# A change to a kernel

A Trainium2 kernel in Tile for eight cores. Each change is traced through the code before it is run; then its result is given, and at the end why.

## The inputs

From the reference program:

~~~python
D_MODEL = 1024
BATCH = 1
SEQ = 128
DEPTH = 2
DEC_BATCH = 1
DEC_SEQ = 512
PAST_LEN = 128
GRID_W = 64
SC_WIDTH = D_MODEL // 2
SC_KERNEL = 3
N_HEADS = 8
QK_DIM = 64
V_DIM = 2 * QK_DIM
ATTN_WIDTH = N_HEADS * V_DIM
CF_WIDTH = D_MODEL // 2
CF_KERNEL = 31
D_FF = 4 * D_MODEL
N_BRANCH = 3
Q_BLOCK = 128
ROPE_BASE = 10000.0
EPS = 1e-6
IN_SIZES = (SC_WIDTH, SC_WIDTH, SC_WIDTH,
            N_HEADS * 2 * QK_DIM, N_HEADS * 2 * QK_DIM, ATTN_WIDTH,
            2 * CF_WIDTH, D_MODEL, D_MODEL, D_MODEL)
IN_COLS = 3 * SC_WIDTH + 2 * N_HEADS * 2 * QK_DIM + ATTN_WIDTH + 2 * CF_WIDTH + N_BRANCH * D_MODEL
kernel_name = "hybrid_diff_flow_gated_branches_step"
_drawn_inputs = setup_float32
def setup_float32(seed: int = 0) -> dict:
    key = jax.random.key(0)
    ks = jax.random.split(key, 40)
    def nrm(i, shape, scale):
        return jax.random.normal(ks[i], shape, jnp.float32) * scale
    def gain(i, shape):
        return 1.0 + 0.05 * jax.random.normal(ks[i], shape, jnp.float32)
    D, L = D_MODEL, DEPTH
    return {
        "x_prompt": nrm(0, (BATCH, SEQ, D), 1.0),
        "x_sample": nrm(1, (DEC_BATCH, DEC_SEQ, D), 1.0),
        "cache_k": nrm(2, (DEC_BATCH, L, PAST_LEN, N_HEADS, 2, QK_DIM), 1.0),
        "cache_v": nrm(3, (DEC_BATCH, L, PAST_LEN, N_HEADS, V_DIM), 1.0),
        "c": nrm(4, (DEC_BATCH, D), 1.0),
        "c_ctx": nrm(5, (D,), 1.0),
        "w_mod": nrm(6, (L, D, 6 * D), 0.5 * D ** -0.5),
        "b_mod": nrm(7, (L, 6 * D), 0.02),
        "g_pre_mix": gain(8, (L, D)),
        "g_post_mix": gain(9, (L, D)),
        "g_pre_mlp": gain(10, (L, D)),
        "g_post_mlp": gain(11, (L, D)),
        "w_in": nrm(12, (L, D, IN_COLS), D ** -0.5),
        "sc_conv_w": nrm(13, (L, SC_KERNEL, SC_WIDTH), SC_KERNEL ** -0.5),
        "sc_w_out": nrm(14, (L, SC_WIDTH, D), SC_WIDTH ** -0.5),
        "lam_q1": nrm(15, (L, QK_DIM), 0.1),
        "lam_k1": nrm(16, (L, QK_DIM), 0.1),
        "lam_q2": nrm(17, (L, QK_DIM), 0.1),
        "lam_k2": nrm(18, (L, QK_DIM), 0.1),
        "subln_g": gain(19, (L, V_DIM)),
        "attn_w_out": nrm(20, (L, ATTN_WIDTH, D), ATTN_WIDTH ** -0.5),
        "cf_conv_w": nrm(21, (L, CF_KERNEL, CF_WIDTH), CF_KERNEL ** -0.5),
        "cf_conv_b": nrm(22, (L, CF_WIDTH), 0.02),
        "cf_ln_g": gain(23, (L, CF_WIDTH)),
        "cf_ln_b": nrm(24, (L, CF_WIDTH), 0.02),
        "cf_w_out": nrm(25, (L, CF_WIDTH, D), CF_WIDTH ** -0.5),
        "cf_b_out": nrm(26, (L, D), 0.02),
        "w_o": nrm(27, (L, D, D), D ** -0.5),
        "w_ff1": nrm(28, (L, D, D_FF), D ** -0.5),
        "w_ff2": nrm(29, (L, D_FF, D), D_FF ** -0.5),
    }
def setup_float32(seed=0):
    import zlib
    import numpy as np
    out = dict(_drawn_inputs(seed))
    spreads = {}
    factors = {'g_post_mlp': 3.016,
     'lam_q1': 7.766,
     'lam_k1': 8.0,
     'lam_q2': 26.003,
     'lam_k2': 6.938,
     'subln_g': 24.623,
     'cf_conv_b': 8.0,
     'cf_ln_g': 27.529,
     'cf_ln_b': 64.0,
     'cf_b_out': 47.271,
     'g_post_mix': 2.789}
    for name, (base, spread) in spreads.items():
        noise = np.random.default_rng([zlib.crc32(name.encode()), seed]).standard_normal(out[name].shape)
        drawn = base * np.exp(spread * noise) if base else spread * noise
        out[name] = __import__('jax').numpy.asarray(drawn.astype(out[name].dtype))
    for name, factor in factors.items():
        out[name] = (out[name] * factor).astype(out[name].dtype)
    return out
def setup_inputs():
    return {k: jnp.asarray(v).astype(jnp.bfloat16) for k, v in setup_float32(0).items()}
~~~

## The kernel

This version passes the check below. Parts that the changes do not touch are left out, as marked.

~~~python
import contextlib
import math
import ml_dtypes
import numpy as np
import concourse.bass as bass
from concourse import mybir
BF = mybir.dt.bfloat16
F32 = mybir.dt.float32
ACT = mybir.ActivationFunctionType
ALU = mybir.AluOpType
AX = mybir.AxisListType
ENG = mybir.EngineType
GROUPS = [list(range(8))]
EPS = 1e-6
def input_shard_spec():
    return {}
def _tables():
    pos = np.arange(512)
    row, col = pos // 64, pos % 64
    inv = 10000.0 ** (-np.arange(16, dtype=np.float64) / 16)
    cos = np.zeros((128, 512), np.float32)
    sin = np.zeros((128, 512), np.float32)
# ... lines 23 to 30 left out
    ident = np.eye(128, dtype=np.float32)
# ... lines 32 to 34 left out
def kernel(tc, ins, outs):
    with contextlib.ExitStack() as ctx:
        _body(tc, ins, outs, ctx)
def _body(tc, ins, outs, ctx):
# ... lines 39 to 44 left out
    ap_ = ctx.enter_context(tc.sbuf_pool(name="acts", bufs=1))
    sp = ctx.enter_context(tc.sbuf_pool(name="small", bufs=4))
# ... lines 47 to 49 left out
    def bank(b, name, dtype=F32):
        return pP.tile([128, 512 if dtype == F32 else 1024], dtype, name=name, tag=f"b{b}{dtype}", offset=2048 * b)
    def bank2(b, name):
        return pP.tile([128, 1024], F32, name=name, tag=f"bb{b}", offset=2048 * b)
    turn = {"f": 0, "n": 0}
    def psF(name, dtype=F32):
        if turn["n"] == 1:
            return bank(6, name, dtype)
        ring = (6, 7) if turn["n"] == 0 else (6, 0, 1, 2)
        turn["f"] = (turn["f"] + 1) % len(ring)
        return bank(ring[turn["f"]], name, dtype)
    def pair(b, name):
        return [bank(b, name), bank(b + 1, name)]
    def mm(out, lhsT, rhs, start, stop):
        return nc.tensor.matmul(out, lhsT=lhsT, rhs=rhs, start=start, stop=stop)
    def half(t, h):
        return t[h][:, 0:320].rearrange("p (d t) -> p d t", t=80)
    def after(dma, inst):
        tc.add_manual_dep(dma.ins, inst.ins.name, mybir.DependencyInfo(mybir.DependencyClass.Sync, mybir.DependencyReason.DATA), reason="pace the loads")
    cst = cp.tile([128, 1472], BF, name="cst")
    nc.sync.dma_start(out=cst[:, 0:448], in_=table[:, 0:448])
    ident, ident2, blk, perm = cst[:, 0:128], cst[:, 128:192], cst[:, 192:320], cst[:, 320:448]
    cosT, sinT = cst[:, 448:960], cst[:, 960:1472]
    vec = cp.tile([80, 128], BF, name="vec")
# ... lines 74 to 76 left out
    xo = ap_.tile([80, 1024], BF, name="xo")
    nc.sync.dma_start(out=xo[0:64, :], in_=ins["x_sample"][0][bass.ds(pid * 64, 64), :])
    nc.sync.dma_start(out=xo[64:80, :], in_=ins["x_prompt"][0][bass.ds(pid * 16, 16), :])
    wmA = wp_.tile([128, 8, 256], BF, name="wmA", tag="wattn")
    nc.sync.dma_start(out=wmA[:], in_=wm[0].rearrange("(k p) c -> p k c", p=128)[:, :, bass.ds(pid * 256, 256)])
    bm = cp.tile([96, 128], BF, name="bm")
# ... lines 83 to 85 left out
    lamv = cp.tile([1, 4, 128], BF, name="lamv")
    for i, n in enumerate(("lam_q1", "lam_k1", "lam_q2", "lam_k2")):
        g.dma_start(out=lamv[0:1, i, :], in_=ins[n].rearrange("(a l) d -> a (l d)", a=1))
    W = {}
    def kp(w):
        return w.rearrange("(k p) c -> p k c", p=128)
    def small_loads():
        for c0 in (0, 64):
            nc.sync.dma_start(out=sv[0:62, c0:c0 + 64], in_=ins["cf_conv_w"].rearrange("l t c -> (l t) c")[:, bass.ds(pid * 64, 64)])
            nc.sync.dma_start(out=sv[62:68, c0:c0 + 64], in_=ins["sc_conv_w"].rearrange("l t c -> (l t) c")[:, bass.ds(pid * 64, 64)])
            nc.sync.dma_start(out=sv[68:70, c0:c0 + 64], in_=ins["cf_conv_b"][:, bass.ds(pid * 64, 64)])
            nc.sync.dma_start(out=sv[70:86, c0:c0 + 64], in_=ins["cf_ln_g"].rearrange("l (r c) -> (l r) c", c=64))
            nc.sync.dma_start(out=sv[86:102, c0:c0 + 64], in_=ins["cf_ln_b"].rearrange("l (r c) -> (l r) c", c=64))
        nc.sync.dma_start(out=sv[102:104, :], in_=ins["subln_g"][:, :])
        nc.sync.dma_start(out=cfb[0:1, :, :], in_=ins["cf_b_out"].rearrange("(a l) d -> a l d", a=1))
        nc.sync.dma_start(out=cst[:, 448:1472], in_=table[:, 448:1472])
    def load_win(l, between=None):
        wi = kp(ins["w_in"][l])
        qkv = wp_.tile([128, 8, 3, 128], BF, name="wqkv")
        r = []
        for j, o in enumerate((1536, 2560, 3584)):
            r.append(nc.sync.dma_start(out=qkv[:, :, j, :], in_=wi[:, :, bass.ds(pid * 128 + o, 128)]))
            if j == 2 and between is not None:
                between()
        ct = wp_.tile([128, 8, 5, 64], BF, name="wct")
        for slot, off in ((3, 1024), (4, 5120), (1, 512), (2, 4608), (0, 0)):
            r.append(nc.sync.dma_start(out=ct[:, :, slot, :], in_=wi[:, :, bass.ds(pid * 64 + off, 64)]))
        gt = wp_.tile([128, 8, 384], BF, name="wgt")
        for i in range(3):
            r.append(nc.sync.dma_start(out=gt[:, :, i * 128:i * 128 + 128], in_=wi[:, :, bass.ds(pid * 128 + 5632 + i * 1024, 128)]))
        W["qkv"], W["ct"], W["gt"] = qkv, ct, gt
        return r
    def load_cache(l):
        ck = wp_.tile([128, 128], BF, name="ck")
        r = [nc.sync.dma_start(out=ck[:], in_=ins["cache_k"][0, l].rearrange("t h c d -> t (h c d)")[:, bass.ds(pid * 128, 128)])]
        vall = wp_.tile([128, 5, 128], BF, name="vall")
        r.append(nc.sync.dma_start(out=vall[:, 0, :], in_=ins["cache_v"][0, l].rearrange("t h e -> t (h e)")[:, bass.ds(pid * 128, 128)]))
        W["ck"], W["vall"] = ck, vall
        return r
    def load_mid(l):
        aw = wp_.tile([128, 8, 1024], BF, name="wattn")
        sc = wp_.tile([128, 4, 1024], BF, name="wsc")
        cf = wp_.tile([128, 4, 1024], BF, name="wcf")
        wo = wp_.tile([128, 8, 1024], BF, name="wo")
        r = [nc.sync.dma_start(out=aw[:], in_=kp(ins["attn_w_out"][l])),
             nc.sync.dma_start(out=sc[:], in_=kp(ins["sc_w_out"][l])),
             nc.sync.dma_start(out=cf[:], in_=kp(ins["cf_w_out"][l])),
             nc.sync.dma_start(out=wo[:], in_=kp(ins["w_o"][l]))]
        W["aw"], W["sc"], W["cf"], W["wo"] = aw, sc, cf, wo
        return r
    def load_ff(l):
        f1 = wp_.tile([128, 8, 512], BF, name="wff1")
        f2 = wp_.tile([128, 4, 1024], BF, name="wff2")
        r = [nc.sync.dma_start(out=f1[:], in_=kp(ins["w_ff1"][l])[:, :, bass.ds(pid * 512, 512)]),
             nc.sync.dma_start(out=f2[:], in_=kp(ins["w_ff2"][l][bass.ds(pid * 512, 512), :]))]
        W["f1"], W["f2"] = f1, f2
        return r
    def const(name, shape, val, dt=F32):
        t = cp.tile(shape, dt, name=name)
        v.memset(t[:], val)
        return t
    ones = const("ones", [128, 128], 1.0, BF)
    n1024 = const("n1024", [128, 1], 1.0 / 1024, BF)
    n512b = const("n512b", [128, 2], 0.0, BF)
    v.memset(n512b[0:64, 0:1], 1.0 / 512)
    v.memset(n512b[64:128, 1:2], 1.0 / 512)
    mhalf = const("mhalf", [128, 2], -0.5)
    ones32 = const("ones32", [128, 128], 1.0)
    warm_src = const("warm_src", [128, 512], 0.0, BF)
    cfs = cp.tile([128, 544], BF, name="cfs")
    cfp = cp.tile([128, 160], BF, name="cfp")
    scs = cp.tile([128, 516], BF, name="scs")
    scp = cp.tile([128, 132], BF, name="scp")
    sv = cp.tile([104, 128], BF, name="sv")
    cfb = cp.tile([128, 2, 1024], BF, name="cfb")
    for t in (cfs, cfp, scs, scp, sv, cfb):
        v.memset(t[:], 0.0)
    def warm(n, cols=512):
        t = psF("warm")
        for _ in range(n):
            mm(t[:, 0:cols], ones[:], warm_src[:, 0:cols], True, True)
    dum = sp.tile([128, 1], F32, name="dum")
    s.activation(dum[:], mhalf[:, 0:1], ACT.Tanh)
    pv = psF("pv", BF)
    nc.tensor.transpose(pv[:, 0:16], vec[0:16, :], ident[0:16, 0:16])
    cv = cp.tile([128, 16], F32, name="cv")
    v.tensor_copy(cv[:], pv[:, 0:16])
    cth = cp.tile([128, 16], F32, name="cth")
    s.activation(cth[:], cv[:], ACT.Tanh, scale=0.5)
    cT = cp.tile([128, 2, 8], BF, name="cT")
    csil = cp.tile([128, 16], F32, name="csil")
    v.scalar_tensor_tensor(csil[:], cth[:], 1.0, cv[:], ALU.add, ALU.mult)
    v.tensor_scalar(cT[:].rearrange("p a k -> p (a k)"), csil[:], 0.5, None, ALU.mult)
    def mod_mm(pm, w, t, t_out):
        for k in range(8):
            mm(pm[:, t_out * 2:t_out * 2 + 2], w[:, k, t * 128:t * 128 + 128], cT[:, :, k], k == 0, k == 7)
    def send(stream, ops, kind):
        res = []
        with tc.collective(replica_groups=GROUPS, shared_outs=[o for o, _, _ in ops], sems=len(ops), stream=stream) as cc:
            incs = []
            for i, (o, a, pat) in enumerate(ops):
                incs.append(cc.remote_dma_broadcast_einops(o, a, remote_sem=cc.sems[i], **{kind: pat}))
            for i, (o, a, pat) in enumerate(ops):
                res.append(cc.wait_inc(cc.sems[i], incs[i], acquire=[o]))
        return res
    xres = ap_.tile([128, 8, 80], F32, name="xres")
    for hf in range(2):
        pt = psF("pxr", BF)
        for k in range(4):
            nc.tensor.transpose(pt[:, k * 80:k * 80 + 80], xo[:, (hf * 4 + k) * 128:(hf * 4 + k) * 128 + 128], ident[0:80, 0:80])
        v.tensor_copy(xres[:, hf * 4:hf * 4 + 4, :].rearrange("p k t -> p (k t)"), pt[:, 0:320])
    pv = psF("pv2", BF)
    nc.tensor.transpose(pv[:, 0:80], vec[:], ident[0:80, 0:80])
    vT = cp.tile([128, 80], F32, name="vT")
    v.tensor_copy(vT[:], pv[:, 0:80])
    pm = psF("pmA")
    for t in range(2):
        mod_mm(pm, wmA, t, t)
    mownA = ap_.tile([128, 4], F32, name="mownA")
    mown_i = v.tensor_copy(mownA[:], pm[:, 0:4])
    pb = psF("pb", BF)
    nc.tensor.transpose(pb[:, 0:96], bm[:], ident[0:96, 0:96])
    bT = cp.tile([128, 2, 48], F32, name="bT")
    v.tensor_copy(bT[:].rearrange("p l k -> p (l k)"), pb[:, 0:96])
    mallA = ap_.tile([128, 8, 4], F32, name="mallA")
    send("m", [(mallA[:], mownA[:], "R p f -> S p R f")], "repeat")
    sqt = ap_.tile([128, 8, 80], BF, name="sqt")
    def stat_mm(pr, k0, k1):
        for k in range(k0, k1):
            mm(pr[0:80, 0:1], sqt[:, k, :], n1024[:], k == 0, k == 7)
    def rstd_a(pr, eps):
        va = sp.tile([80, 1], F32, name="va")
        v.tensor_scalar(va[:], pr[0:80, 0:1], eps, None, ALU.add)
        return va
    def rstd_b(pr, va):
        rs = sp.tile([80, 1], BF, name="rs")
        g.tensor_tensor(rs[:], va[:], mhalf[0:80, 0:1], ALU.pow)
        mm(pr[:, 128:208], rs[:].broadcast_to([80, 128]), ident[0:80, 0:80], True, True)
        rb = sp.tile([128, 80], BF, name="rb")
        s.activation(rb[:], pr[:, 128:208], ACT.Copy)
        return rb
    def bc(rb):
        return rb[:].unsqueeze(1).broadcast_to([128, 4, 80])
    def post_norm_add(pt, gain, eps, ready=None, out=None):
        pg = ap_.tile([128, 8, 80], BF, name="pg")
        pr = psF("pr")
        for h in range(2):
            if ready is not None:
                ready(h)
            hs = slice(h * 4, h * 4 + 4)
            s.activation(sqt[:, hs], half(pt, h), ACT.Square)
            stat_mm(pr, h * 4, h * 4 + 4)
        for h in range(2):
            hs = slice(h * 4, h * 4 + 4)
            if h == 1:
                va = rstd_a(pr, eps)
                warm(2)
            v.tensor_tensor(pg[:, hs], half(pt, h), gain[:, hs], ALU.mult)
        rb = rstd_b(pr, va)
        warm(3)
        for h in range(2):
            hs = slice(h * 4, h * 4 + 4)
            v.tensor_tensor(pg[:, hs], pg[:, hs], bc(rb), ALU.mult)
        for h in range(2):
            hs = slice(h * 4, h * 4 + 4)
            v.tensor_tensor((xres if out is None else out)[:, hs], xres[:, hs], pg[:, hs], ALU.add)
    def pre_norm(S, H):
        pr = psF("pr2")
        xS = ap_.tile([128, 8, 80], BF, name="xS")
        for h in range(2):
            hs = slice(h * 4, h * 4 + 4)
            s.activation(sqt[:, hs], xres[:, hs], ACT.Square)
            stat_mm(pr, h * 4, h * 4 + 4)
        rb = None
        if S is not None:
            for h in range(2):
                hs = slice(h * 4, h * 4 + 4)
                v.tensor_tensor(xS[:, hs], xres[:, hs], S[:, hs], ALU.mult)
        va = rstd_a(pr, EPS)
        if S is not None:
            warm(2)
        rb = rstd_b(pr, va)
        if S is not None:
            warm(6)
        return rb, xS
    def pre_out(rb, xS, H):
        out = []
        for h in range(2):
            hs = slice(h * 4, h * 4 + 4)
            ho = ap_.tile([128, 4, 80], BF, name="hown", tag=f"hown{h}")
            v.tensor_tensor(xS[:, hs], xS[:, hs], bc(rb), ALU.mult)
            i = v.tensor_tensor(ho[:], xS[:, hs], H[:, hs], ALU.add)
            out += [ho[:, 0:2, :], ho[:, 2:4, :]]
        return out, i
    def gather_h(hown, tag):
        hh = [ap_.tile([128, 2, 8, 2, 80], BF, name=f"{tag}{i}") for i in range(2)]
        send("h", [(hh[i // 2][:, i % 2], hown[i], "R p k j -> S p R k j") for i in range(4)], "repeat")
        return lambda k: hh[k // 4][:, (k % 4) // 2, :, k % 2, :]
    rb0, xS0 = pre_norm(None, None)
    MOD = [cp.tile([128, 48, 2], F32, name=f"mod{l}") for l in range(2)]
    DER = [cp.tile([128, 4, 8, 2], F32, name=f"der{l}") for l in range(2)]
    def bias_mod(eng, l, a, b, src):
        eng.tensor_tensor(MOD[l][:, a:b, :].rearrange("p (r t) c -> p r t c", r=8), src,
                          bT[:, l, a:b].rearrange("p (r t) -> p r t", r=8).unsqueeze(3).broadcast_to([128, 8, (b - a) // 8, 2]), ALU.add)
    def derive(eng, l, i):
        b, add = ((1, 1.0), (2, 0.0), (4, 1.0), (5, 0.0))[i]
        gv = vT[:, 16 + i * 16 + l * 8:16 + i * 16 + l * 8 + 8].unsqueeze(2).broadcast_to([128, 8, 2])
        eng.scalar_tensor_tensor(DER[l][:, i, :, :], MOD[l][:, b * 8:b * 8 + 8, :], add, gv, ALU.add, ALU.mult)
    EXP = {}
    def expand(eng, l, n, dep=None):
        m, d = MOD[l], DER[l]
        src = {"S1": d[:, 0], "G1": d[:, 1], "S2": d[:, 2], "G2": d[:, 3], "H1": m[:, 0:8], "H2": m[:, 24:32]}[n]
        t = ap_.tile([128, 8, 80], BF, name=f"x{n}", tag=f"x{n}")
        for j0, j1, c in ((0, 64, 0), (64, 80, 1)):
            o, a = t[:, :, j0:j1], src[:, :, c:c + 1].broadcast_to([128, 8, j1 - j0])
            i = eng.tensor_copy(o, a)
            if dep is not None:
                after(i, dep)
        EXP[n] = t
    bias_mod(v, 0, 0, 16, mallA[:].rearrange("p r (t c) -> p r t c", c=2))
    derive(v, 0, 0)
    expand(v, 0, "S1")
    expand(g, 0, "H1")
    for h in range(2):
        hs = slice(h * 4, h * 4 + 4)
        v.tensor_tensor(xS0[:, hs], xres[:, hs], EXP["S1"][:, hs], ALU.mult)
    hown, hown_i = pre_out(rb0, xS0, EXP["H1"])
    hh = gather_h(hown, "h")
    first_loads = load_win(0, lambda: small_loads())
    first_loads += load_cache(0)
# ... lines 316 to 320 left out
    for i, (pool, tag) in enumerate(((ap_, "h20"), (ap_, "h21"), (wp_, "kva0"), (wp_, "kva1"), (wp_, "wmx"))):
        t = pool.tile([128, 8, 256], BF, name=f"wmB{i}", tag=tag)
        off = pid * 512 + 2048 + i * 256 if i < 2 else pid * 768 + (i - 2) * 256
        after(nc.sync.dma_start(out=t[:], in_=kp(wm[0 if i < 2 else 1])[:, :, bass.ds(off, 256)]), hown_i)
        wmB.append(t)
    mid_loads = load_mid(0)
    CW, SW, LNG, LNB, SUBG, CVB = [], [], [], [], [], []
    nlam = cp.tile([128, 2], F32, name="nlam")
    svT = cp.tile([128, 104], F32, name="svT")
    def setup_layer(l, dep=None):
        def dp(i):
            if dep is not None:
                after(i, dep)
        wpt = cp.tile([128, 32], BF, name=f"wpt{l}")
        dp(g.memset(wpt[:], 0.0))
        dp(g.tensor_scalar(wpt[64:128, 1:32], svT[64:128, l * 31:l * 31 + 31], 0.5, None, ALU.mult))
        dp(g.tensor_scalar(wpt[0:64, 0:31], svT[0:64, l * 31:l * 31 + 31], 0.5, None, ALU.mult))
        cw = cp.tile([128, 32, 64], BF, name=f"cw{l}")
        dp(g.tensor_tensor(cw[:], ident2.unsqueeze(1).broadcast_to([128, 32, 64]), wpt[:].unsqueeze(2).broadcast_to([128, 32, 64]), ALU.mult))
        CW.append(cw)
        sw = cp.tile([128, 2, 2, 64], BF, name=f"sw{l}")
        dp(g.memset(sw[:], 0.0))
        b0 = 62 + l * 3
        for (rows, i, b, tap) in ((64, 0, 0, 0), (0, 1, 0, 1), (64, 1, 0, 2), (0, 0, 1, 0), (64, 0, 1, 1), (0, 1, 1, 2)):
            dp(g.tensor_scalar(sw[rows:rows + 64, i, b, :], ident2[rows:rows + 64, :], svT[rows:rows + 64, b0 + tap:b0 + tap + 1], None, ALU.mult))
        SW.append(sw)
        CVB.append(svT[:, 68 + l:69 + l])
        lg = cp.tile([128, 2, 8], F32, name=f"lg{l}")
        dp(g.tensor_scalar(lg[:, 0, :], svT[:, 70 + l * 8:78 + l * 8], 0.5, None, ALU.mult))
        dp(g.tensor_scalar(lg[:, 1, :], svT[:, 86 + l * 8:94 + l * 8], 0.5, None, ALU.mult))
        LNG.append(lg[:, 0, :])
        LNB.append(lg[:, 1, :])
        sg = cp.tile([128, 1], F32, name=f"sg{l}")
        dp(g.tensor_scalar(sg[:], svT[:, 102 + l:103 + l], 1.0 - (0.8 - 0.6 * math.exp(-0.3 * l)), None, ALU.mult))
        SUBG.append(sg)
    def setup_lam():
        lpr = cp.tile([1, 2, 2, 64], F32, name="lpr")
        for i in range(2):
            v.tensor_tensor(lpr[0:1, i].rearrange("p l d -> p (l d)"), lamv[0:1, 2 * i, :], lamv[0:1, 2 * i + 1, :], ALU.mult)
        lsm = cp.tile([1, 4], F32, name="lsm")
        v.tensor_reduce(lsm[:], lpr[:].rearrange("p i l d -> p (i l) d"), AX.X, ALU.add)
        lex = cp.tile([1, 4], F32, name="lex")
        s.activation(lex[:], lsm[:], ACT.Exp)
        lng_ = cp.tile([1, 2], F32, name="lneg")
        v.tensor_tensor(lng_[:], lex[0:1, 2:4], lex[0:1, 0:2], ALU.subtract)
        for l in range(2):
            v.tensor_scalar(lng_[0:1, l:l + 1], lng_[0:1, l:l + 1], -(0.8 - 0.6 * math.exp(-0.3 * l)), None, ALU.add)
        pl = psF("pl")
        mm(pl[:, 0:2], ones32[0:1, :], lng_[:], True, True)
        v.tensor_copy(nlam[:], pl[:, 0:2])
    def setup_vectors():
        pv2 = psF("pv3", BF)
        nc.tensor.transpose(pv2[:, 0:104], sv[:], ident[0:104, 0:104])
        v.tensor_copy(svT[:], pv2[:, 0:104])
    kvout = [ap_.tile([128, 2, 128], BF, name=f"kvout{l}") for l in range(2)]
    kva = [None, None]
    for l in range(2):
        qkv, ct, gt, vall, ck = W["qkv"], W["ct"], W["gt"], W["vall"], W["ck"]
        sndY = ap_.tile([128, 8, 80], BF, name="sndY")
        sndO = ap_.tile([128, 8, 80], BF, name="sndO")
        sndG = [ap_.tile([128, 8, 80], BF, name=f"sndG{i}") for i in range(3)]
        rcvY = ap_.tile([128, 8, 80], BF, name="rcvY")
        rcvO = ap_.tile([128, 8, 80], BF, name="rcvO")
        rcvG = [ap_.tile([128, 8, 80], BF, name=f"rcvG{i}") for i in range(3)]
        def pmm(dst, lhs, k, smp):
            j0, j1 = (0, 64) if smp else (64, 80)
            return mm(dst.rearrange("p (r j) -> p r j", r=8), lhs, hh(k)[:, :, j0:j1], k == 0, k == 7)
        pq = [pair(2 * j, n) for j, n in enumerate(("pq", "pk", "pvv"))]
        def qkv_part(j, k0, k1):
            for k in range(k0, k1):
                i = pmm(pq[j][0][:, 0:512], qkv[:, k, j, :], k, True)
            for k in range(k0, k1):
                pmm(pq[j][1][:, 0:128], qkv[:, k, j, :], k, False)
            return i
        for j in range(3):
            qkv_part(j, 0, 2)
        qT = ap_.tile([128, 640], BF, name="qT")
        kT = ap_.tile([128, 768], BF, name="kT")
        raw = [ap_.tile([128, 512], BF, name=f"raw{j}") for j in range(2)]
        rdst = ((qT, 0, 512, 0.125), (kT, 128, 640, 1.0))
        def rope_a(j):
            dst, so, po, sc = rdst[j]
            s.activation(raw[j][:], pq[j][0][:, 0:512], ACT.Copy, scale=sc)
            s.activation(dst[:, po:po + 128], pq[j][1][:, 0:128], ACT.Copy, scale=sc)
        def rope_b(j):
            dst, so, po, sc = rdst[j]
            pw = psF("pw")
            mm(pw[:, 0:512], perm, raw[j][:], True, True)
            t1 = ap_.tile([128, 512], BF, name="rt1")
            t2 = ap_.tile([128, 512], BF, name="rt2")
            v.tensor_tensor(t1[:], raw[j][:], cosT, ALU.mult)
            v.tensor_tensor(t2[:], pw[:, 0:512], sinT, ALU.mult)
            v.tensor_tensor(dst[:, so:so + 512], t1[:], t2[:], ALU.add)
        if l == 0:
            setup_lam()
        last_qkv = qkv_part(0, 2, 8)
        rope_a(0)
        qkv_part(1, 2, 8)
        rope_a(1)
        rope_b(0)
        qkv_part(2, 2, 8)
        if l == 0:
            setup_vectors()
            setup_layer(0)
        vT_ = ap_.tile([128, 640], BF, name="vTs")
        s.activation(vT_[:, 0:512], pq[2][0][:, 0:512], ACT.Copy)
        s.activation(vT_[:, 512:640], pq[2][1][:, 0:128], ACT.Copy)
        rope_b(1)
        if l == 1:
            mid_loads = load_mid(1)
            for d in mid_loads[:3]:
                after(d, last_qkv)
            for n in ("G1", "S2", "H2", "G2"):
                expand(g, 1, n, last_qkv)
        xt = ap_.tile([128, 640], BF, name="xt")
        bgs = ap_.tile([128, 8, 40], BF, name="bgs")
        def fill_gen():
            w4 = lambda k: ct[:, k, 3:5, :].rearrange("p a c -> p (a c)")
            w2 = lambda k: ct[:, k, 1:3, :].rearrange("p a c -> p (a c)")
            for (smp, a, b, fs, sc_) in ((True, 0, 512, cfs, scs), (False, 512, 640, cfp, scp)):
                n = b - a
                step = 2 if smp else 8
                pt = psF("pxz")
                for k in range(8):
                    pmm(pt[:, 0:n], w4(k), k, smp)
                    if k % step == step - 1 and k < 7:
                        yield
                s.activation(xt[64:128, a:b], pt[64:128, 0:n], ACT.Tanh, scale=0.5)
                s.activation(xt[0:64, a:b], pt[0:64, 0:n], ACT.Copy)
                yield
                pt1 = psF("pca") if smp or not turn["n"] else bank(5, "pca")
                for k in range(8):
                    pmm(pt1[:, 0:n], w2(k), k, smp)
                    if k % step == step - 1 and k < 7:
                        yield
                v.scalar_tensor_tensor(fs[64:128, 15:15 + n], xt[64:128, a:b], 1.0, pt1[64:128, 0:n], ALU.add, ALU.mult)
                v.tensor_tensor(sc_[0:64, 1:1 + n], xt[0:64, a:b], pt1[0:64, 0:n], ALU.mult)
                v.tensor_copy(fs[0:64, 14:14 + n], fs[64:128, 15:15 + n])
                g.tensor_copy(sc_[64:128, 0:n], sc_[0:64, 1:1 + n])
                yield
            pb_ = psF("pbg")
            for k in range(8):
                for b in range(2):
                    mm(pb_[b * 64:b * 64 + 64, 0:320].rearrange("p (r j) -> p r j", r=8), ct[:, k, 0, :],
                       hh(k).rearrange("p r (j two) -> p r j two", two=2)[:, :, :, 1 - b], k == 0, k == 7)
                if k % 2 == 1 and k < 7:
                    yield
            s.activation(bgs[:].rearrange("p r j -> p (r j)"), pb_[:, 0:320], ACT.Copy)
            yield
            pcv = psF("pcv")
# ... lines 471 to 490 left out
            if l == 0:
# ... lines 492 to 496 left out
                mownB = ap_.tile([128, 20], F32, name="mownB")
                after(mid_loads[3], v.tensor_copy(mownB[:], pm[:, 0:20]))
                mallB = ap_.tile([128, 8, 20], F32, name="mallB")
# ... lines 500 to 511 left out
            for t in (1, 0, 2):
                for hf in range(2):
                    pg = psF("pg")
                    for k in range(8):
                        mm(pg[:, 0:320].rearrange("p (r j) -> p r j", j=80), gt[:, k, t * 128:t * 128 + 128], hh(k)[:, hf * 4:hf * 4 + 4, :], k == 0, k == 7)
                        if k == 3:
                            yield
                    i = s.activation(sndG[t][:, hf * 4:hf * 4 + 4, :], pg[:, 0:320].rearrange("p (r j) -> p r j", j=80), ACT.Sigmoid)
                    state["gate"] = i
                    if hf:
# ... lines 522 to 525 left out
        def fill(n):
            for _ in range(n):
                if next(fg, "end") == "end":
                    return False
            return True
        fill(4)
        pt = bank(4, "pvt", BF)
        for i in range(5):
            nc.tensor.transpose(pt[:, i * 128:i * 128 + 128], vT_[:, i * 128:i * 128 + 128], ident)
        nc.tensor.transpose(pt[:, 640:768], kT[:, 640:768], ident)
        nc.tensor.transpose(pt[:, 768:896], ck[:], ident)
        v.tensor_copy(kT[:, 0:128], pt[:, 768:896])
        v.tensor_copy(vall[:, 1:5, :].rearrange("p a e -> p (a e)"), pt[:, 0:512])
        s.activation(kvout[l][:, 1, :], pt[:, 512:640], ACT.Copy)
        s.activation(kvout[l][:, 0, :], pt[:, 640:768], ACT.Copy)
        PB = {}
        aT = ap_.tile([128, 5, 4, 128], BF, name="aT", tag="five")
        aTp = ap_.tile([128, 128], BF, name="aTp")
        on = ap_.tile([128, 5, 128], BF, name="on")
        exD = {}
        def scores(i, c):
            tiles = []
            if True:
                r0 = c * 64
                t = bank2(2 * c, "pS")
                if i < 4:
                    q0 = i * 128
                    mm(t[:, 0:512], qT[r0:r0 + 64, q0:q0 + 128], kT[r0:r0 + 64, 0:512], True, True)
                    mm(t[:, 512:640], qT[r0:r0 + 64, q0:q0 + 128], kT[r0:r0 + 64, 512:640], True, True)
                else:
                    mm(t[:, 0:128], qT[r0:r0 + 64, 512:640], kT[r0:r0 + 64, 640:768], True, True)
                nk = 640 if i < 4 else 128
                nm = sp.tile([128, 1], F32, name="nm")
                v.tensor_reduce(nm[:], t[:, 0:nk], AX.X, ALU.max, negate=True)
                tiles.append((t, nm, nk))
            return tiles
        def expo(i, c, tiles):
            t, nm, nk = tiles[c]
            e = ap_.tile([128, 640], BF, name="ex", tag=f"ex{i % 2}{c}")
            sm = sp.tile([128, 1], F32, name="sm")
            s.activation(e[:, 0:nk], t[:, 0:nk], ACT.Exp, bias=nm[:], accum_out=sm[:])
            exD[i, c] = (e, sm)
        def scale(i, c):
            e, sm = exD[i, c]
            rc = sp.tile([128, 1], F32, name="rc")
            v.reciprocal(rc[:], sm[:])
            d = sp.tile([128, 128], BF, name="dg")
            if c == 0:
                v.tensor_scalar(d[:], ident, rc[:], None, ALU.mult)
            else:
                v.tensor_scalar(d[:], ident, rc[:], nlam[:, l:l + 1], ALU.mult, ALU.mult)
            exD[i, c] = (e, d)
        def combine(i):
# ... lines 579 to 591 left out
        PO = {}
        def avmm(i):
# ... lines 594 to 600 left out
            osq = sp.tile([128, 128], BF, name="osq")
            oss = sp.tile([128, 1], F32, name="oss")
            s.activation(osq[:], po, ACT.Square, accum_out=oss[:])
            oms = sp.tile([128, 1], F32, name="oms")
            v.tensor_scalar(oms[:], oss[:], 1.0 / 128, EPS, ALU.mult, ALU.add)
            ors = sp.tile([128, 1], F32, name="ors")
            g.tensor_tensor(ors[:], oms[:], mhalf[:, 0:1], ALU.pow)
            return po, ors
        def o_scale(i, po, ors):
            v.tensor_scalar(on[:, i, :], po, ors[:], None, ALU.mult)
        def o_out(i):
            pot = PO[i][:, 128:192].bitcast(BF)
            nc.tensor.transpose(pot, on[:, i, :], ident)
            if i < 4:
                v.tensor_scalar(sndO[:, 2 * i:2 * i + 2, 0:64], pot.rearrange("p (r j) -> p r j", r=2), SUBG[l][:], None, ALU.mult)
            else:
                v.tensor_scalar(sndO[:, :, 64:80], pot.rearrange("p (r j) -> p r j", r=8), SUBG[l][:], None, ALU.mult)
        zr, yr = rcvY[:, :, 0:40], rcvY[:, :, 40:80]
        zc = ap_.tile([128, 8, 40], F32, name="zc")
        zq = ap_.tile([128, 8, 40], BF, name="zq")
        yp = ap_.tile([128, 4, 80], BF, name="yp")
        zp = ap_.tile([128, 4, 80], BF, name="zp")
        zt = ap_.tile([128, 8, 40], BF, name="zt")
        def packed(t, par, b):
            return t[par * 64:par * 64 + 64, :, :].rearrange("p r (j two) -> p r j two", two=2)[:, :, :, 1 - b]
        def unpacked(t, par, b):
            return t[b * 64:b * 64 + 64].rearrange("p (r q) j -> p r q j", q=2)[:, :, par, :]
        def ln1():
            pz = state["pz"] = bank(3, "pz")
            for r in range(8):
                mm(pz[:, 0:40], blk, rcvY[:, r, 0:40], r == 0, r == 7)
            v.tensor_tensor(zc[:], zr, pz[:, 0:40].unsqueeze(1).broadcast_to([128, 8, 40]), ALU.subtract)
            s.activation(zq[:], zc[:], ACT.Square)
            for par in range(2):
                for b in range(2):
                    g.tensor_copy(packed(yp, par, b), unpacked(yr, par, b))
        def ln2():
# ... lines 638 to 640 left out
            zva = sp.tile([40, 2], F32, name="zva")
            v.tensor_scalar(zva[:], pz[0:40, 64:66], EPS, None, ALU.add)
            zrs = state["zrs"] = sp.tile([40, 2], BF, name="zrs")
# ... lines 644 to 649 left out
        def ln3():
            pz, zrs = state["pz"], state["zrs"]
            for b in range(2):
                mm(pz[b * 64:b * 64 + 64, 128:168], zrs[:, b:b + 1].broadcast_to([40, 64]), ident[0:40, 0:40], True, True)
            v.tensor_tensor(zc[:], zc[:], pz[:, 128:168].unsqueeze(1).broadcast_to([128, 8, 40]), ALU.mult)
            v.tensor_tensor(zc[:], zc[:], LNG[l].unsqueeze(2).broadcast_to([128, 8, 40]), ALU.mult)
            v.tensor_tensor(zc[:], zc[:], LNB[l].unsqueeze(2).broadcast_to([128, 8, 40]), ALU.add)
        def ln4():
            s.activation(zt[:], zc[:], ACT.Tanh)
            for par in range(2):
                for b in range(2):
                    v.scalar_tensor_tensor(packed(zp, par, b), unpacked(zt, par, b), 1.0, unpacked(zc, par, b), ALU.add, ALU.mult)
# ... lines 662 to 665 left out
        for n in range(7):
# ... lines 667 to 678 left out
            if n == 4:
                s.activation(dum[:], mhalf[:, 0:1], ACT.Sigmoid)
                turn["n"] = 2
            if n < 6:
# ... lines 683 to 697 left out
        ln2()
        fill(1)
        ln3()
        fill(2)
        ln4()
        while fill(1):
            pass
        for d in load_ff(l):
            after(d, state["gate"])
        aw, sc, cf, wo = W["aw"], W["sc"], W["cf"], W["wo"]
        ya, yb, yc = pair(0, "ya"), pair(2, "yb"), pair(4, "yc")
        mt = ap_.tile([128, 3, 8, 80], BF, name="mt")
        def gate(gi, y, h):
            hs = slice(h * 4, h * 4 + 4)
            if gi == 2:
                v.tensor_tensor(mt[:, gi, hs], rcvG[gi][:, hs, :], half(y, h), ALU.mult)
            else:
                s.activation(mt[:, gi, hs], half(y, h), ACT.Copy)
                v.tensor_tensor(mt[:, gi, hs], rcvG[gi][:, hs, :], mt[:, gi, hs], ALU.mult)
        for d in range(8):
            for k in range(8):
                first_b = mm(half(yb, d // 4)[:, d % 4, :], aw[:, k, d * 128:d * 128 + 128], rcvO[:, k, :], k == 0, k == 7)
        for d in range(8):
            for k in range(4):
                mm(half(ya, d // 4)[:, d % 4, :], sc[:, k, d * 128:d * 128 + 128], yp[:, k, :], k == 0, k == 3)
        for h in range(2):
            gate(1, yb, h)
        for h in range(2):
            gate(0, ya, h)
            hs = slice(h * 4, h * 4 + 4)
            v.tensor_tensor(mt[:, 1, hs], mt[:, 1, hs], mt[:, 0, hs], ALU.add)
        for d in range(8):
            mm(half(yc, d // 4)[:, d % 4, :], cfb[:, l, d * 128:d * 128 + 128], ones[:, 0:80], True, False)
            for k in range(4):
                mm(half(yc, d // 4)[:, d % 4, :], cf[:, k, d * 128:d * 128 + 128], zp[:, k, :], False, k == 3)
            if d % 4 == 3:
                h = d // 4
                hs = slice(h * 4, h * 4 + 4)
                gate(2, yc, h)
                v.tensor_tensor(mt[:, 2, hs], mt[:, 2, hs], mt[:, 1, hs], ALU.add)
        pw = pair(2, "pwo")
        for kk in range(2):
            for d in range(8):
                for k in range(kk * 4, kk * 4 + 4):
                    mm(half(pw, d // 4)[:, d % 4, :], wo[:, k, d * 128:d * 128 + 128], mt[:, 2, k, :], k == 0 and d % 4 == 0, k == 7 and d % 4 == 3)
        post_norm_add(pw, EXP["G1"], EPS)
        rb, xS = pre_norm(EXP["S2"], EXP["H2"])
        hown, _ = pre_out(rb, xS, EXP["H2"])
        h2a = gather_h(hown, "h2")
        kva[l] = wp_.tile([128, 8, 2, 128], BF, name=f"kva{l}")
        send("k", [(kva[l][:], kvout[l][:], "R p f e -> S p R f e")], "repeat")
        nc.sync.dma_start(out=nck[0, l].rearrange("t h c d -> t h (c d)"), in_=kva[l][:, :, 0, :])
        nc.sync.dma_start(out=ncv[0, l], in_=kva[l][:, :, 1, :])
        f1, f2 = W["f1"], W["f2"]
        ft = ap_.tile([128, 4, 8, 80], BF, name="ft", tag="five")
        for fp in range(2):
            pf = [pair(0, "pf"), pair(4, "pf")] if fp == 0 else [pair(2, "pf"), pair(0, "pf")]
            for kh in range(2):
                for fi in range(2):
                    for hf in range(2):
                        for k in ((0, 1) if kh == 0 else range(2, 8)):
                            f = fp * 2 + fi
                            i = mm(half(pf[fi], hf), f1[:, k, f * 128:f * 128 + 128], h2a(k)[:, hf * 4:hf * 4 + 4, :], k == 0, k == 7)
                        if kh == 1:
                            rl = ap_.tile([128, 4, 80], BF, name="rl", tag=f"rl{hf}")
                            s.activation(rl[:], half(pf[fi], hf), ACT.Relu)
                            v.tensor_tensor(ft[:, f, hf * 4:hf * 4 + 4, :], rl[:], rl[:], ALU.mult)
                if l == 0 and fp == 0 and kh == 1:
                    setup_layer(1, i)
                    for dm in load_win(1) + load_cache(1):
                        after(dm, i)
        fsnd2 = [ap_.tile([128, 2, 8, 2, 80], BF, name=f"fsnd{i}", tag=f"h2{i}") for i in range(2)]
        frcv2 = [ap_.tile([128, 2, 8, 2, 80], BF, name=f"frcv{i}", tag=f"h{i}") for i in range(2)]
        def pieces(t2):
            last = t2[1][:, 1].rearrange("p r d j -> p (r d j)").rearrange("p (d r j) -> p d r j", d=2, r=8)
            return [t2[0][:, 0], t2[0][:, 1], t2[1][:, 0], last[:, 0:1].rearrange("p d r j -> p r d j"), last[:, 1:2].rearrange("p d r j -> p r d j")]
        fsnd, frcv = pieces(fsnd2), pieces(frcv2)
        with tc.collective(replica_groups=GROUPS, shared_outs=frcv, sems=5, stream="f") as cc:
            incs = []
            for d in range(8):
                pf = pair((4, 2, 0)[d % 3], "pf2")
                for hf in range(2):
                    for k in range(4):
                        mm(half(pf, hf), f2[:, k, d * 128:d * 128 + 128], ft[:, k, hf * 4:hf * 4 + 4, :], k == 0, k == 3)
                    pc_ = d // 2 if d < 6 else d - 3
                    dst = fsnd[pc_][:, hf * 4:hf * 4 + 4, d % 2 if d < 6 else 0, :]
                    if hf:
                        s.activation(dst, half(pf, hf), ACT.Copy)
                    else:
                        v.tensor_copy(dst, half(pf, hf))
                if l == 0 and d == 3:
                    s.activation(dum[:], mhalf[:, 0:1], ACT.Exp)
                if d % 2 or d >= 6:
                    incs.append(cc.remote_dma_broadcast_einops(frcv[pc_], fsnd[pc_], remote_sem=cc.sems[pc_], rearrange="R p S d j -> S p R d j"))
            for i in range(5):
                cc.wait_inc(cc.sems[i], incs[i], acquire=[frcv[i]])
        pf = pair(4, "pfs")
        def reduce_piece(p):
            d0, n = ((0, 2), (2, 2), (4, 2), (6, 1), (7, 1))[p]
            for r in range(8):
                mm(half(pf, d0 // 4)[:, d0 % 4:d0 % 4 + n, :], ident, frcv[p][:, r], r == 0, r == 7)
        for i in range(3):
            reduce_piece(i)
        def reduce_half(h):
            if h == 1:
                reduce_piece(3)
                reduce_piece(4)
        xb = ap_.tile([128, 8, 80], BF, name="xb", tag="xS") if l else None
        post_norm_add(pf, EXP["G2"], EPS, ready=reduce_half, out=xb)
        if l == 0:
            rb, xS = pre_norm(EXP["S1"], EXP["H1"])
            hown, _ = pre_out(rb, xS, EXP["H1"])
            hh = gather_h(hown, "h")
    yo = ap_.tile([80, 2, 512], BF, name="yo", tag="xo")
    yall = [wp_.tile([80, 8, 512], BF, name=f"yall{h}", tag=("wattn", "wo")[h]) for h in range(2)]
    with tc.collective(replica_groups=GROUPS, shared_outs=[y[:] for y in yall], sems=2, stream="h") as cc:
        incs = []
        for h in range(2):
            pT = psF("pT", BF)
            for k in range(4):
                nc.tensor.transpose(pT[0:80, k * 128:k * 128 + 128], xb[:, h * 4 + k, :], ident)
            s.activation(yo[:, h, :], pT[0:80, 0:512], ACT.Copy)
            incs.append(cc.remote_dma_broadcast_einops(yall[h][:], yo[:, h, :], remote_sem=cc.sems[h], repeat="R p f -> S p R f"))
        for h in range(2):
            cc.wait_inc(cc.sems[h], incs[h], acquire=[yall[h][:]])
    for h in range(2):
        cs = slice(h * 512, h * 512 + 512)
        nc.sync.dma_start(out=y_s[0].rearrange("(r p) d -> p r d", p=64)[:, :, cs], in_=yall[h][0:64, :, :])
        nc.scalar.dma_start(out=y_p[0].rearrange("(r p) d -> p r d", p=16)[:, :, cs], in_=yall[h][64:80, :, :])
~~~

## The check

Each version is built for the chip and then run in the instruction-level simulator with its race detector on. The run must end, and the outputs must be finite and agree with the reference within bounds. A version can fail by a data race, a semaphore race, a deadlock, NaN or inf, wrong values, a read of memory that it has not written, or a refusal by the build. The simulator fills memory that was never written with NaN and refuses most reads of bytes that still belong to an earlier tile. Tile gives a tile its slot at its first write; tiles of one tag take their slots in the order in which the code first writes them, while other ready work may be reordered; a deadlock over slots is found when the kernel is built.

## Change 1, to the kernel above

~~~diff
--- before.py
+++ after.py
@@ -146,6 +146,7 @@
         return t
     ones = const("ones", [128, 128], 1.0, BF)
     n1024 = const("n1024", [128, 1], 1.0 / 1024, BF)
+    n512c = const("n512c", [128, 1], 1.0 / 512, BF)
     n512b = const("n512b", [128, 2], 0.0, BF)
     v.memset(n512b[0:64, 0:1], 1.0 / 512)
     v.memset(n512b[64:128, 1:2], 1.0 / 512)
@@ -161,7 +162,7 @@
     for t in (cfs, cfp, scs, scp, sv, cfb):
         v.memset(t[:], 0.0)
     def warm(n, cols=512):
-        t = psF("warm")
+        t = bank(0, "warm")
         for _ in range(n):
             mm(t[:, 0:cols], ones[:], warm_src[:, 0:cols], True, True)
     dum = sp.tile([128, 1], F32, name="dum")
@@ -227,7 +228,7 @@
     def bc(rb):
         return rb[:].unsqueeze(1).broadcast_to([128, 4, 80])
     def post_norm_add(pt, gain, eps, ready=None, out=None):
-        pg = ap_.tile([128, 8, 80], BF, name="pg")
+        pg = ap_.tile([128, 8, 80], BF, name="pg", tag="mt")
         pr = psF("pr")
         for h in range(2):
             if ready is not None:
@@ -277,6 +278,85 @@
             i = v.tensor_tensor(ho[:], xS[:, hs], H[:, hs], ALU.add)
             out += [ho[:, 0:2, :], ho[:, 2:4, :]]
         return out, i
+    pre = {}
+    def prep_sums():
+        xb = ap_.tile([128, 8, 80], BF, name="xbf")
+        sx = ap_.tile([128, 8, 80], BF, name="sxs", tag="xt")
+        v.tensor_copy(xb[:], xres[:])
+        s.activation(sx[:], xres[:], ACT.Square)
+        pre["xb"], pre["sx"] = xb, sx
+    def prep_mm(b):
+        pr = bank(b, "prA")
+        for k in range(8):
+            mm(pr[0:80, 0:1], pre["sx"][:, k, :], n1024[:], k == 0, k == 7)
+        pre["pr"] = pr
+    def prep_fin(S):
+        ac = sp.tile([80, 1], F32, name="ac")
+        v.tensor_scalar(ac[:], pre["pr"][0:80, 0:1], EPS, None, ALU.add)
+        xs = ap_.tile([128, 8, 80], BF, name="xs2", tag="xS")
+        v.tensor_tensor(xs[:], pre["xb"][:], S[:], ALU.mult)
+        pre["ac"], pre["xs"] = ac, xs
+    def double_norm(pt, gain, S, H, ready=None):
+        xb, xs, ac = pre["xb"], pre["xs"], pre["ac"]
+        pg = ap_.tile([128, 8, 80], BF, name="pg", tag="mt")
+        ps_ = ap_.tile([128, 8, 80], BF, name="ps_", tag="xt")
+        u = ap_.tile([128, 8, 80], BF, name="u", tag="vTs")
+        w = ap_.tile([128, 8, 80], BF, name="w", tag="on")
+        pr, prb = bank(6, "pr"), bank(7, "prb")
+        hs = [slice(0, 4), slice(4, 8)]
+        for h in range(2):
+            if ready is not None:
+                ready(h)
+            s.activation(sqt[:, hs[h]], half(pt, h), ACT.Square)
+            stat_mm(pr, h * 4, h * 4 + 4)
+            v.tensor_tensor(pg[:, hs[h]], half(pt, h), gain[:, hs[h]], ALU.mult)
+            if h == 0:
+                v.tensor_tensor(u[:, hs[h]], pg[:, hs[h]], xb[:, hs[h]], ALU.mult)
+        va = rstd_a(pr, EPS)
+        rs = sp.tile([80, 1], BF, name="rs")
+        g.tensor_tensor(rs[:], va[:], mhalf[0:80, 0:1], ALU.pow)
+        for h in range(2):
+            s.activation(w[:, hs[h]], pg[:, hs[h]], ACT.Square)
+        v.tensor_tensor(u[:, hs[1]], pg[:, hs[1]], xb[:, hs[1]], ALU.mult)
+        for k in range(8):
+            mm(prb[0:80, 0:1], u[:, k, :], n512c[:], k == 0, k == 7)
+        for k in range(8):
+            mm(prb[0:80, 1:2], w[:, k, :], n1024[:], k == 0, k == 7)
+        v.tensor_tensor(ps_[:, hs[0]], pg[:, hs[0]], S[:, hs[0]], ALU.mult)
+        bc2 = sp.tile([80, 2], F32, name="bc2")
+        v.tensor_copy(bc2[:], prb[0:80, 0:2])
+        v.tensor_tensor(ps_[:, hs[1]], pg[:, hs[1]], S[:, hs[1]], ALU.mult)
+        mm(pr[:, 128:208], rs[:].broadcast_to([80, 128]), ident[0:80, 0:80], True, True)
+        rb = sp.tile([128, 80], BF, name="rb")
+        s.activation(rb[:], pr[:, 128:208], ACT.Copy)
+        t1 = sp.tile([80, 1], F32, name="t1")
+        g.tensor_tensor(t1[:], bc2[:, 1:2], rs[:], ALU.mult)
+        g.tensor_tensor(t1[:], t1[:], bc2[:, 0:1], ALU.add)
+        g.tensor_tensor(t1[:], t1[:], rs[:], ALU.mult)
+        v.tensor_tensor(ps_[:, hs[0]], ps_[:, hs[0]], bc(rb), ALU.mult)
+        v.tensor_scalar(t1[:], t1[:], ac[:], EPS, ALU.add, ALU.max)
+        rs2 = sp.tile([80, 1], BF, name="rs2")
+        g.tensor_tensor(rs2[:], t1[:], mhalf[0:80, 0:1], ALU.pow)
+        warm(2)
+        mm(prb[:, 128:208], rs2[:].broadcast_to([80, 128]), ident[0:80, 0:80], True, True)
+        rb2 = sp.tile([128, 80], BF, name="rb2")
+        s.activation(rb2[:], prb[:, 128:208], ACT.Copy)
+        warm(6)
+        v.tensor_tensor(ps_[:, hs[1]], ps_[:, hs[1]], bc(rb), ALU.mult)
+        for h in range(2):
+            v.tensor_tensor(ps_[:, hs[h]], ps_[:, hs[h]], xs[:, hs[h]], ALU.add)
+        out = []
+        for h in range(2):
+            ho = ap_.tile([128, 4, 80], BF, name="hown", tag=f"hown{h}")
+            v.tensor_tensor(ps_[:, hs[h]], ps_[:, hs[h]], bc(rb2), ALU.mult)
+            v.tensor_tensor(ho[:], ps_[:, hs[h]], H[:, hs[h]], ALU.add)
+            out += [ho[:, 0:2, :], ho[:, 2:4, :]]
+        pre["upd"] = (pg, rb)
+        return out
+    def update_x():
+        pg, rb = pre["upd"]
+        v.tensor_tensor(pg[:], pg[:], rb[:].unsqueeze(1).broadcast_to([128, 8, 80]), ALU.mult)
+        v.tensor_tensor(xres[:], xres[:], pg[:], ALU.add)
     def gather_h(hown, tag):
         hh = [ap_.tile([128, 2, 8, 2, 80], BF, name=f"{tag}{i}") for i in range(2)]
         send("h", [(hh[i // 2][:, i % 2], hown[i], "R p k j -> S p R k j") for i in range(4)], "repeat")
@@ -372,6 +452,7 @@
         pv2 = psF("pv3", BF)
         nc.tensor.transpose(pv2[:, 0:104], sv[:], ident[0:104, 0:104])
         v.tensor_copy(svT[:], pv2[:, 0:104])
+    prep_sums()
     kvout = [ap_.tile([128, 2, 128], BF, name=f"kvout{l}") for l in range(2)]
     kva = [None, None]
     for l in range(2):
@@ -413,6 +494,7 @@
             v.tensor_tensor(dst[:, so:so + 512], t1[:], t2[:], ALU.add)
         if l == 0:
             setup_lam()
+        prep_mm(7)
         last_qkv = qkv_part(0, 2, 8)
         rope_a(0)
         qkv_part(1, 2, 8)
@@ -422,7 +504,7 @@
         if l == 0:
             setup_vectors()
             setup_layer(0)
-        vT_ = ap_.tile([128, 640], BF, name="vTs")
+        vT_ = ap_.tile([128, 640], BF, name="vTs", tag="vTs")
         s.activation(vT_[:, 0:512], pq[2][0][:, 0:512], ACT.Copy)
         s.activation(vT_[:, 512:640], pq[2][1][:, 0:128], ACT.Copy)
         rope_b(1)
@@ -432,7 +514,7 @@
                 after(d, last_qkv)
             for n in ("G1", "S2", "H2", "G2"):
                 expand(g, 1, n, last_qkv)
-        xt = ap_.tile([128, 640], BF, name="xt")
+        xt = ap_.tile([128, 640], BF, name="xt", tag="xt")
         bgs = ap_.tile([128, 8, 40], BF, name="bgs")
         def fill_gen():
             w4 = lambda k: ct[:, k, 3:5, :].rearrange("p a c -> p (a c)")
@@ -541,7 +623,7 @@
         PB = {}
         aT = ap_.tile([128, 5, 4, 128], BF, name="aT", tag="five")
         aTp = ap_.tile([128, 128], BF, name="aTp")
-        on = ap_.tile([128, 5, 128], BF, name="on")
+        on = ap_.tile([128, 5, 128], BF, name="on", tag="on")
         exD = {}
         def scores(i, c):
             tiles = []
@@ -704,9 +786,10 @@
             pass
         for d in load_ff(l):
             after(d, state["gate"])
+        prep_fin(EXP["S2"])
         aw, sc, cf, wo = W["aw"], W["sc"], W["cf"], W["wo"]
         ya, yb, yc = pair(0, "ya"), pair(2, "yb"), pair(4, "yc")
-        mt = ap_.tile([128, 3, 8, 80], BF, name="mt")
+        mt = ap_.tile([128, 3, 8, 80], BF, name="mt", tag="mt")
         def gate(gi, y, h):
             hs = slice(h * 4, h * 4 + 4)
             if gi == 2:
@@ -740,10 +823,11 @@
             for d in range(8):
                 for k in range(kk * 4, kk * 4 + 4):
                     mm(half(pw, d // 4)[:, d % 4, :], wo[:, k, d * 128:d * 128 + 128], mt[:, 2, k, :], k == 0 and d % 4 == 0, k == 7 and d % 4 == 3)
-        post_norm_add(pw, EXP["G1"], EPS)
-        rb, xS = pre_norm(EXP["S2"], EXP["H2"])
-        hown, _ = pre_out(rb, xS, EXP["H2"])
+        hown = double_norm(pw, EXP["G1"], EXP["S2"], EXP["H2"])
         h2a = gather_h(hown, "h2")
+        update_x()
+        if l == 0:
+            prep_sums()
         kva[l] = wp_.tile([128, 8, 2, 128], BF, name=f"kva{l}")
         send("k", [(kva[l][:], kvout[l][:], "R p f e -> S p R f e")], "repeat")
         nc.sync.dma_start(out=nck[0, l].rearrange("t h c d -> t h (c d)"), in_=kva[l][:, :, 0, :])
@@ -762,6 +846,10 @@
                             rl = ap_.tile([128, 4, 80], BF, name="rl", tag=f"rl{hf}")
                             s.activation(rl[:], half(pf[fi], hf), ACT.Relu)
                             v.tensor_tensor(ft[:, f, hf * 4:hf * 4 + 4, :], rl[:], rl[:], ALU.mult)
+                if l == 0 and fp == 1 and kh == 0:
+                    prep_mm(6)
+                if l == 0 and fp == 1 and kh == 1:
+                    prep_fin(EXP["S1"])
                 if l == 0 and fp == 0 and kh == 1:
                     setup_layer(1, i)
                     for dm in load_win(1) + load_cache(1):
@@ -803,11 +891,13 @@
                 reduce_piece(3)
                 reduce_piece(4)
         xb = ap_.tile([128, 8, 80], BF, name="xb", tag="xS") if l else None
-        post_norm_add(pf, EXP["G2"], EPS, ready=reduce_half, out=xb)
         if l == 0:
-            rb, xS = pre_norm(EXP["S1"], EXP["H1"])
-            hown, _ = pre_out(rb, xS, EXP["H1"])
+            hown = double_norm(pf, EXP["G2"], EXP["S1"], EXP["H1"], ready=reduce_half)
             hh = gather_h(hown, "h")
+            update_x()
+            prep_sums()
+        else:
+            post_norm_add(pf, EXP["G2"], EPS, ready=reduce_half, out=xb)
     yo = ap_.tile([80, 2, 512], BF, name="yo", tag="xo")
     yall = [wp_.tile([80, 8, 512], BF, name=f"yall{h}", tag=("wattn", "wo")[h]) for h in range(2)]
     with tc.collective(replica_groups=GROUPS, shared_outs=[y[:] for y in yall], sems=2, stream="h") as cc:
~~~

### Trace

1. The hunks in diff order.
 - `n512c` is a new [128,1] BF constant.
 - `warm` moves from the `psF` ring to `bank(0)`.
 - `pg` takes tag "mt".
 - New helpers are `prep_sums` (`xbf`; `sxs` on tag "xt"), `prep_mm(b)` (`prA` on bank b), `prep_fin` (`ac`; `xs2` on tag "xS"), `double_norm` (tags mt, xt, vTs, on; banks 6, 7; warm on 0) and `update_x`.
 - `prep_sums()` is called before the layer loop, and `prep_mm(7)` before `last_qkv`.
 - Explicit tags go on `vTs`, `xt`, `on`, `mt`.
 - `prep_fin(EXP["S2"])` follows `load_ff`.
 - `double_norm` and `update_x` replace the middle norms, with `prep_sums` for l=0.
 - `prep_mm(6)` and `prep_fin(EXP["S1"])` sit in the second FF pass of l=0.
 - The tail uses `double_norm` for l=0 and `post_norm_add` for l=1.

2. Does the algebra still give the reference? The new residual is x + pg·rs. Its mean square is mean x² + 2·rs·mean(x·pg) + rs²·mean(pg²). Column 0 of `prb` sums `u` = pg·xb with 1/512, which is 2·mean(x·pg); column 1 sums `w` = pg² with 1/1024. `t1` is ((col1·rs) + col0)·rs, then `ac` = mean x² + EPS is added. The output is (pg·S·rb + xb·S)·rb2 + H, which equals x_new·S·rstd + H. The `rs` in the scalar path is the same bf16 value broadcast into `rb`, so the two agree. `ALU.max` with EPS keeps the pow base positive. The bf16 copies `xb`, `u`, `w` round to the same grade as the earlier bf16 `pg`, `xS` and `sqt`; 1024-term sums accumulate in fp32.

3. Is `xb` current at each use? Copy 1 is made before the loop from the initial `xres` and serves the l=0 mix. `update_x` then changes `xres`, and `prep_sums` makes copy 2 for the l=0 tail. The tail's `update_x` and `prep_sums` make copy 3 for the l=1 mix. After the l=1 mix `update_x` runs, and `post_norm_add` reads `xres` itself. The updates are all accounted for: three `double_norm` calls, three `update_x` calls.

4. Which S is used? `EXP["S2"]` is looked up just after the fill loop ends, and the printed lines from there to the old `pre_norm` contain no `expand`. For `EXP["S1"]`, the first lookup moves from the end of l=0 to fp=1, kh=1. No printed line between those points calls `expand`, so the earlier lookup picks the same tile. The actual layer-1 `expand` of S1 lies in left-out lines, before both points.

5. Tag "xt", one slot: the first writes go `sxs`, `xt` (l=0), `ps_`, `sxs`, `ps_`, `sxs`, `xt` (l=1), `ps_`. Each predecessor's last reader comes before the next writer: `sxs` 1 is read by `prep_mm(7)` before `fill_gen` starts; `sxs` 2 by `prep_mm(6)` before the tail's `ps_`; `sxs` 3 by the l=1 `prep_mm(7)`. `ps_` ends with the `ho` add. No cycle.

6. Tag "mt" (3840 bytes per partition, `pg` 1280): `mt` is last read by the `wo` matmuls, which `pg` already needs through `pt`. The mix `pg` ends in `update_x`, before the tail `pg`. Tag "vTs": `vT_` ends at the `pvt` transposes, `u` at the prb matmuls. Tag "on": it ends at the `o_out` transposes; `w` is 640 elements against 5×128 = 640. Tag "xS": `xS0`, `xs2` for the l=0 mix, `xs2` for its tail, `xs2` for the l=1 mix, then `xb`; each before `xb` ends in the adds of its own `double_norm` or `pre_out`. These chains run forward.

7. Does `prA` on bank 7 block the ring? `prep_mm(7)` writes it, and its only reader is the `ac` `tensor_scalar` in `prep_fin`, much later in the code. In between, `rope_b` and `setup_vectors` call `psF`; with `turn["n"]` 0 the ring is (6, 7), so a `pw` takes bank 7 and needs `prA` released. A strict code-order schedule would stop here: `pw` feeds `qT` or `kT`, and `prep_fin` follows attention in the text.
 The test is what `ac` waits for: the eight prA matmuls, the immediate EPS and a slot of `ac` in a pool with four buffers. Nothing from rope or attention is among its operands. It is ready work once the matmuls finish, and ready work may be moved ahead, so VectorE can issue it while `pw` waits for the bank. PE likewise has `qkv_part` matmuls that do not use bank 7. The release is reachable, so no cycle follows. Where `turn["n"]` is set to 1 or back to 0 is left out; any ring value only changes who waits.

8. `prep_mm(6)` at fp=1, kh=0: `pf` holds pairs 2 and 0, and no `psF` call occurs before `prep_fin` at kh=1. Bank 6 is free again for `pr`.

9. PSUM groups inside `double_norm`: `pr` column 0 runs from k=0 in h=0 to k=7 in h=1. The matmuls between are `reduce_piece` in bank 5; none enters bank 6. In `prb` the column-0 group is closed before column 1 starts. The Trainium skill's PSUM page says `first_mm` clears bits over the bank and not data, so column 0 survives; the 128:208 broadcast is a third, later group. Engine reads of these banks against matmuls are ordered by Tile's bank tracking.

10. `warm` in bank 0: in the mix norm `ya` is already gated and `pw` is in banks 2, 3. In the tail `pfs` is in 4, 5, and the last bank-0 `pf2` (d=5) has been copied out. The warm tile has no readers, so it frees after its matmuls and `pf` pair(0) follows. Warm calls in left-out lines, if any, add waits; their tiles have no data dependants.

11. Operands: GpSimd reads `va`, `bc2`, `rs`, `t1`, `mhalf`, all SBUF; `prb` reaches it only through the VectorE copy, as the PSUM page requires since GpSimd cannot touch PSUM. VectorE multiplies with at most one PSUM input. `tensor_scalar` with pointer `ac` and an immediate starts at partition 0 throughout. `n512c` is memset before use; `rs2` is written before its broadcast. Every read has a writer.

12. Space: `xbf` adds 1280 bytes while the separate `pg` slot goes; `rb2` adds 4×160 bytes, and the few [80,1] or [80,2] tiles little more. The total cannot be formed from the printed lines, but the growth is small.

13. Sends: `double_norm` returns four [128,2,80] slices, as `pre_out` did, on the same `hown0/1` tags and stream "h". No wait disappears with the removed calls.

14. Weighing: no certain fault was met. The riskiest new access is the late read of `pre["pr"]` on bank 7; it closes on `v.tensor_scalar(ac[:], pre["pr"][0:80, 0:1], EPS, ...)` depending on nothing but the prA matmuls. A slot deadlock there remains the leading alternative, with space behind it. The forecast is a pass.

Verdict before the run: it passes the check (chance of passing: 73 in 100).

### Result

The version deadlocked.

~~~text
concourse.bass_interp.DeadlockException: Deadlock detected!
Tile pw_418 (needed by I-419, InstMatmult from kernel.py::64) is waiting for a slot of tag 'b7dt.float32' of pool 'ps' (bufs=1); all of that tag's slots are held by prA_381.
If the tiles on a line above must be live at the same time, raise bufs= for their tag or give some of them another tag.
If tiles on the same bytes must be live at the same time, give one of them other bytes, for example with offset= or a larger ring window.
Core 0, ins I-326, InstDMACopy from kernel.py::133 deadlocked waiting for instruction I-924, InstTensorCopy from kernel.py::580 to complete in instruction I-326
Core 0, ins I-423, InstTensorTensor from kernel.py::493 deadlocked waiting for instruction I-419, InstMatmult from kernel.py::64 to complete in instruction I-423
Core 0, ins I-424, InstTensorTensor from kernel.py::494 deadlocked waiting for instruction I-423, InstTensorTensor from kernel.py::493 to complete in instruction I-424
Core 0, ins I-425, InstMatmult from kernel.py::64 deadlocked waiting for instruction I-419, InstMatmult from kernel.py::64 to start in instruction I-425
Core 0, ins I-426, InstMatmult from kernel.py::64 deadlocked waiting for instruction I-425, InstMatmult from kernel.py::64 to start in instruction I-426
Core 0, ins I-431, InstMatmult from kernel.py::64 deadlocked waiting for instruction I-430, InstMatmult from concourse/kerne
~~~

## Trying a fix

`pw_418` waits for the only slot of `b7dt.float32`, which `prA_381` holds. `prep_mm(7)` writes `prA`; its only read, the `ac` `tensor_scalar`, stands in `prep_fin`, after attention. In between, `rope_b(0)` puts `pw` on bank 7. I-419 is its `perm` matmul, I-423 the `sinT` product that reads it, and I-424 the add. I-425, next in the text, is of `qkv_part(2, 2, 8)`, in other banks, yet waits for I-419 to start, so queue order holds. VectorE likely stands at I-423 just so, before the `ac` read that would free bank 7. Step 7 saw the hold but relied on hoisting. The change's deferred read is at fault; the list is cut at I-431. The repair can read `prA` directly after its matmuls. Doing it inside `prep_mm` also shortens bank 6's hold; another bank would only move the hold.

~~~diff
--- before.py
+++ after.py
@@ -290,11 +290,11 @@
         for k in range(8):
             mm(pr[0:80, 0:1], pre["sx"][:, k, :], n1024[:], k == 0, k == 7)
-        pre["pr"] = pr
+        ac = sp.tile([80, 1], F32, name="ac")
+        v.tensor_scalar(ac[:], pr[0:80, 0:1], EPS, None, ALU.add)
+        pre["ac"] = ac
     def prep_fin(S):
-        ac = sp.tile([80, 1], F32, name="ac")
-        v.tensor_scalar(ac[:], pre["pr"][0:80, 0:1], EPS, None, ALU.add)
         xs = ap_.tile([128, 8, 80], BF, name="xs2", tag="xS")
         v.tensor_tensor(xs[:], pre["xb"][:], S[:], ALU.mult)
-        pre["ac"], pre["xs"] = ac, xs
+        pre["xs"] = xs
     def double_norm(pt, gain, S, H, ready=None):
         xb, xs, ac = pre["xb"], pre["xs"], pre["ac"]
~~~

The `ac` read now precedes every rope instruction on VectorE and needs only the `prA` matmuls, so bank 7 is free before `pw` asks for it. Three `ac` tiles in all fit four buffers, each last read in its `double_norm`, and no bytes are added. The value is unchanged. A hidden fault is the main risk: `warm` now sits in bank 0, which `pS` shares, and calls in left-out lines could meet it. A pass is still likelier. Chance of passing: 80 in 100.

The patched version passed the check.

The run confirms that the early `ac` read frees bank 7 in time; the patched version was not run on a chip. It does not show what kept the late read from being moved ahead, so VectorE's place stays a reading. The patch cures the fault and keeps the change's overlap; only the small read moves. The `prep_mm(6)` half was not tested alone. The printed lines show no other place to mend.

## Why change 1 failed

The rule comes from how Tile places tiles and from the deadlock message: tiles on the same bytes keep their first writes in program order, and each waits for the last use of the tile before it. A last use written after the next tile's first write may be out of reach. Before the change each norm wrote and finished reading its own `pr`, and no statistics tile held a ring bank across rope.

On a chip. The build stops while the instructions are being ordered, so no program exists and nothing reaches a chip.

The trace in hindsight. Step 7 found the exact spot and closed it wrongly: "It is ready work once the matmuls finish, and ready work may be moved ahead". It took permission to reorder as a guarantee that VectorE would bring forward an instruction written after all of attention. The operands of `ac` were checked correctly, but that hoist did not come here. The step's appeal to PE fails too: the `qkv_part` matmul I-425 does not use bank 7, yet the message shows it waiting for I-419 to start.

The last words of step 7, "any ring value only changes who waits", miss that the printed rings for values 1 and 2 do not contain bank 7, so the value decides whether `psF` asks for that bank at all. The rotation could also have been counted: over the printed `psF` calls `pl` takes bank 6 and the next call, in `rope_b(0)`, bank 7, as far as left-out lines add none.

Step 14 rested the pass on the same closure, although it kept a slot deadlock as the leading alternative. Step 8 holds for `prep_mm(6)`: no printed `psF` call falls between it and `prep_fin(EXP["S1"])`.

To carry over. When a change splits a PSUM producer from its reader, list every later tile on the same bytes up to the reader, whatever its tag or dtype, rotating rings included. If one is written before the reader, do not count on the scheduler to bring the reader forward.
